# A change to a kernel

A Trainium2 kernel in raw Bass. Each change is traced through the code before it is run; then its result is given, and at the end why.

## The inputs

From the reference program:

~~~python
D_MODEL = 1024
BATCH = 1
SEQ = 256
DEPTH = 1
DEC_BATCH = 1
DEC_SEQ = 64
PAST_LEN = 512
CHUNK = 64
N_META = 16
Q_BLOCK = 128
M_HEADS = 4
M_DK = D_MODEL // M_HEADS
M_DV = D_MODEL // M_HEADS
M_QK = M_HEADS * M_DK
M_V = M_HEADS * M_DV
CONV_W = 4
A_HEADS = 8
NOPE_DIM = 128
ROPE_DIM = 64
V_HEAD = 128
Q_LORA = 3 * D_MODEL // 8
KV_LORA = D_MODEL // 4
ROPE_THETA = 10000.0
ATTN_SCALE = (NOPE_DIM + ROPE_DIM) ** -0.5
N_EXPERTS = 32
TOP_K = 4
D_FF = D_MODEL
SWIGLU_LIMIT = 7.0
SWIGLU_ALPHA = 1.702
MOE_BLOCK = 128
EPS = 1e-6
IN_SIZES = (2 * M_QK, M_V, M_V, M_HEADS, M_HEADS, Q_LORA, KV_LORA, ROPE_DIM, D_MODEL, D_MODEL)
IN_SPLITS = tuple(int(s) for s in np.cumsum(IN_SIZES)[:-1])
D_IN = int(sum(IN_SIZES))
kernel_name = 'hybrid_mlstm_mla_moe_stream_step'
~~~

The reference program's inputs, by name, type and shape:

~~~text
x_prompt: float32 [1, 256, 1024]
x_sample: float32 [1, 64, 1024]
cache_kv_latent: float32 [1, 1, 512, 256]
cache_k_rope: float32 [1, 1, 512, 64]
state_mlstm_C: float32 [1, 1, 4, 256, 256]
state_mlstm_n: float32 [1, 1, 4, 256]
state_mlstm_m: float32 [1, 1, 4]
state_conv: float32 [1, 1, 3, 2048]
meta_tokens: float32 [16, 1024]
g_mix_norm: float32 [1, 1024]
w_in: float32 [1, 1024, 6856]
b_if: float32 [1, 8]
w_conv: float32 [1, 4, 2048]
b_conv: float32 [1, 2048]
g_mh_norm: float32 [1, 1024]
w_proj_a: float32 [1, 1024, 1024]
g_q_norm: float32 [1, 384]
g_kv_norm: float32 [1, 256]
w_uq: float32 [1, 384, 1536]
w_uk: float32 [1, 256, 8, 128]
w_uv: float32 [1, 256, 8, 128]
w_proj_b: float32 [1, 1024, 1024]
w_out: float32 [1, 1024, 1024]
g_ffn_norm: float32 [1, 1024]
w_router: float32 [1, 1024, 32]
b_router: float32 [1, 32]
w_gate_up: float32 [1, 32, 1024, 2048]
b_gate_up: float32 [1, 32, 2048]
w_down: float32 [1, 32, 1024, 1024]
b_down: float32 [1, 32, 1024]
g_final_norm: float32 [1024]
~~~

## The kernel

This version passes the check below. Parts that the changes do not touch are left out, as marked.

~~~python
import concourse.bass as bass
import numpy as np
from concourse import mybir
from contextlib import ExitStack
F32 = mybir.dt.float32
I32 = mybir.dt.int32
U32 = mybir.dt.uint32
ALU = mybir.AluOpType
ACT = mybir.ActivationFunctionType
AX = mybir.AxisListType
D = 1024
KD = D // 128
TS, TM, TX = 64, 16, 256
TP = TM + TX
NT = TS + TP
PAST = 512
ROWS = [(0, 128), (128, 128), (256, NT - 256)]
CHUNKS = [(0, 64), (64, 16)] + [(80 + 64 * c, 64) for c in range(4)]
# ... lines 19 to 21 left out
NE, TOPK, BLK = 32, 4, 64
MAXB = NE + NT * TOPK // BLK
NB1 = MAXB + 2
SCALE = float(np.float32((NOPE + ROPE) ** -0.5))
EPS = 1e-6
LIMIT, ALPHA = 7.0, 1.702
NEG = -1e30
CONST_AT = {}
_at = 0
for _name, _n in [("ident", 128), ("ones", 128), ("below", 128), ("cos", NT), ("sin", NT), ("swap", 64),
                  ("mask", NT), ("sel", 4 * 128), ("expert", NE), ("block", NB1), ("lane", 1),
# ... lines 33 to 36 left out
def constants():
    c = np.zeros((128, CONST_N), np.float32)
    def put(name, a):
        o, n = CONST_AT[name]
        c[:a.shape[0], o:o + n] = a
    put("ident", np.eye(128))
    put("ones", np.ones((128, 128)))
    put("below", np.triu(np.ones((128, 128)), 1))
    half = ROPE // 2
    pos = np.concatenate([TM + PAST + np.arange(TS), np.arange(TP)]).astype(np.float32)
    freq = np.float32(10000.0) ** (-np.arange(half, dtype=np.float32) / np.float32(half))
    ang = (pos[None, :] * freq[:, None].astype(np.float32)).astype(np.float32)
    put("cos", np.concatenate([np.cos(ang), np.cos(ang)]))
    put("sin", np.concatenate([-np.sin(ang), np.sin(ang)]))
    put("swap", np.roll(np.eye(ROPE), half, axis=0))
# ... lines 52 to 58 stand in the diff
    put("sel", sel.reshape(4, 512))
    put("expert", np.tile(np.arange(NE), (128, 1)))
    put("block", np.tile(np.arange(NB1), (128, 1)))
    p = np.arange(128)[:, None]
    put("lane", p % 32)
    put("slot", np.tile(np.arange(BLK), (128, 1)))
    put("thr", np.tile(np.array([-1] + [BLK * n for n in range(1, 6)]), (128, 1)))
    first = np.repeat([c0 for c0, _ in ROWS], TOPK)[None, :]
    put("tok4", TOPK * (first + p - NT))
    put("pad", np.concatenate([TOPK * NT + p % BLK, 2 * (TOPK * NT + p % BLK) + p // BLK,
                               np.where(p % BLK, 2 * NT, NT - 1)], axis=1))
# ... lines 70 to 73 left out
SLOT = 4096
UPSLOT, DNSLOT = [4, 5, 3, 0], [1, 2]
def by_chunk(pair, h, src):
    return [(pair[:, TS * h:TS * h + TS], src[:, 0:TS]),
            (pair[:, 2 * TS + TM * h:2 * TS + TM * h + TM], src[:, TS:TS + TM]),
            (pair[:, 2 * (TS + TM):2 * NT].rearrange("p (c h t) -> p c h t", c=4, h=2)[:, :, h, :],
             src[:, TS + TM:NT].rearrange("p (c t) -> p c t", c=4))]
FILL_AT = {"q": 0, "ql": 1, 0: 2, 3: 3, 5: 4, 6: 5}
FILL_MLA = [("qk", n) for n in range(1, 16)] + [("v", n) for n in range(8)]
def mla_fill(hp, at):
    n = 6 * hp + FILL_AT[at] if at in FILL_AT else len(FILL_MLA)
    return FILL_MLA[n] if n < len(FILL_MLA) else None
def mlstm_fill(c, s):
    if c < 2:
# ... lines 88 to 93 stand in the diff
    j += [("cq", 0), ("igfr",), ("cq", 1), ("cq", 2)]
    j += [("ckv", 0), ("ckv", 1)] + [("cacheT", t) for t in range(4)] + [("ssq",), ("ssk",), ("krs",)]
    j += [("qk", 0)]
    for hp in range(4):
# ... lines 98 to 100 left out
        if hp == 0:
            j += [("kvrow", t) for t in range(4)] + [("cols",)]
        j += [mla_fill(hp, "q")] + [("qrs", hp, h) for h in (0, 1)] + [("ql", hp, i) for i in range(4)]
        j += [mla_fill(hp, "ql")]
        for n in range(8):
# ... lines 106 to 109 left out
            if n >= 2:
                j += [("ol", hp, n - 2)]
            if 1 <= n <= 6:
                j += [("pT", hp, n - 1, p) for p in range(2 if n == 1 else 1)]
# ... lines 114 to 126 stand in the diff
        if c:
            j += [("hT", c - 1)]
    j += [("hT", 5), ("g", 0), ("g", 1)]
    for n in range(8):
# ... lines 131 to 141 left out
def build(nc, i, o, x_rows_dram, y_rows_dram):
    with ExitStack() as ctx:
        def sb(name, shape, dt=F32):
            return ctx.enter_context(nc.sbuf_tensor(name, shape, dt))
        def sem(name):
            return ctx.enter_context(nc.semaphore(name))
        ring = sb("ring", [128, 6 * SLOT])
        r_xt = sb("r_xt", [128, KD * NT])
        r_o = sb("r_o", [128, KD * NT])
        r_kv = sb("r_kv", [128, 3968])
        r_qk = sb("r_qk", [128, 16 * (NT + 3)])
        r_v = sb("r_v", [128, KD * NT])
        r_c = sb("r_c", [128, 4112])
        const = sb("const", [128, CONST_N])
        bgu = sb("bgu", [128, 512])
        vec_rows = sb("vec_rows", [128, 128])
        conv_rows = sb("conv_rows", [48, 128])
        vec = sb("vec", [128, 112])
        convst = sb("convst", [128, 3, 16])
        b_router_b = sb("b_router_b", [128, NE])
        u_pad = sb("u_pad", [128, 2, NT + 6])
        sig = sb("sig", [128, 2, NT + 3])
        tail = sb("tail", [128, 2, 3, 16])
        tailrow = sb("tailrow", [96, 128])
        ss = sb("ss", [128, 16])
# ... lines 167 to 174 stand in the diff
        def cst(name, rows=128):
            at, n = CONST_AT[name]
            return const[0:rows, at:at + n]
        def r3(ap, a):
            return ap.rearrange("p (a b) -> p a b", a=a)
        ident = cst("ident")
        scratch = ring[:, 4 * SLOT:6 * SLOT]
        x_rows = r3(scratch[:, 0:3072], 3)
        xn_rows = r3(scratch[:, 3072:6144], 3)
        bd_rows = r_v[0:NE, 0:1024]
        xT = r3(r_xt[:, :], KD)
        qk = r3(r_qk[:, :], 16)
        vT = r3(r_v[:, :], KD)
        oT = r3(ring[:, 3 * SLOT:3 * SLOT + KD * NT], KD)
# ... lines 189 to 194 left out
        sq = r3(r_v[:, 0:5 * NT], 5)
        w_if = r3(r_qk[:, 4880:4880 + 512], KD)
        kr_raw = r_v[0:64, 5 * NT:6 * NT]
        kr_tmp = r_v[0:64, 6 * NT:7 * NT]
# ... lines 199 to 213 stand in the diff
        qx = r3(scratch[0:64, 2688:3360], 2)
        olat = scratch[:, 3360:4704].rearrange("p (r h t) -> p r h t", r=2, h=2)
        prob = r3(scratch[:, 4704:5856], 2)
        pT = scratch[:, 5856:7136].rearrange("p (b k q) -> p b k q", b=2, k=5)
        ukT = scratch[:, 7136:7648].rearrange("p (h r) -> p h r", h=2)
        qtmp = scratch[0:64, 7648:7984]
        cache_row = r3(r_c[:, 0:1280], 4)
        cache_lat = r3(r_c[:, 1280:2304], 2)
        cache_kr = r_c[0:64, 2304:2816]
        ovT = r3(r_o[:, :], KD)
        mixed = r3(r_kv[:, 0:KD * NT], KD)
        x1 = r3(r_c[:, 0:3072], 3)
# ... lines 226 to 231 left out
        def small(n, rows=128):
# ... lines 233 to 235 left out
            return r_qk[0:rows, a:a + n]
# ... lines 237 to 279 left out
        def up_w(k):
            at = UPSLOT[k // 2] * SLOT + 2 * D * (k % 2)
            return ring[:, at:at + 2 * D]
        def y_turn(t, r):
            n = 3 * r + t
            at = 4 * SLOT + D * n if n < 8 else 3 * SLOT + D * (n - 8)
            return ring[0:ROWS[t][1], at:at + D]
        def dn_w(j):
            at = DNSLOT[j // 2] * SLOT + 2 * D * (j % 2)
            return ring[:, at:at + 2 * D].rearrange("p (h f) -> p h f", h=2)
# ... lines 290 to 292 left out
        bank_full = [sem(f"bank_full{b}") for b in range(8)]
        bank_free = [sem(f"bank_free{b}") for b in range(8)]
        def bank(name):
            return banks[JOB[name] % 8]
        def filled(eng, *name):
            n = JOB[name]
            eng.wait_ge(bank_full[n % 8], n // 8 + 1)
        def taken(eng, *name):
            n = JOB[name]
            eng.wait_ge(bank_free[n % 8], n // 8 + 1)
        ld_const, ld_vec, ld_mem, ld_late, ld_ident, ld_bgu = map(sem, (
            "ld_const", "ld_vec", "ld_mem", "ld_late", "ld_ident", "ld_bgu"))
        ld_x = [sem(f"ld_rows{t}") for t in range(3)]
        ld_cache, ld_x1, ld_C, stored_kv = sem("ld_cache"), sem("ld_x1"), sem("ld_C"), sem("stored_kv")
        slot_in = [sem(f"slot_in{n}") for n in range(4)]
        up_in = [sem(f"up_in{n}") for n in range(8)]
        dn_in = [sem(f"dn_in{n}") for n in range(4)]
        (rms_v, rms_s, xn_ready, cq_ready, kv_ready, kr_ready, low_v, low_s, conv_done, sig_ready, qk_ready,
         tail_done, pad_set, ones_set, n_set, lg_d, lg_a, gates_x, gates4, wprev_ready, e_ready, q_scaled, hs_v, hs_s,
         hn_ready, q_ready, pmax, pnorm, mix_a, x1_ss, x1_v, x1_s, x2_ready, chosen_set, gate_x, gate_e, moe_tab,
         stored, stored_c) = map(sem, (
             "rms_v", "rms_s", "xn_ready", "cq_ready", "kv_ready", "kr_ready", "low_v", "low_s", "conv_done",
             "sig_ready", "qk_ready", "tail_done", "pad_set", "ones_set", "n_set", "lg_d", "lg_a", "gates_x", "gates4",
             "wprev_ready", "e_ready", "q_scaled", "hs_v", "hs_s", "hn_ready", "q_ready", "pmax", "pnorm", "mix_a",
             "x1_ss", "x1_v", "x1_s", "x2_ready", "chosen_set", "gate_x", "gate_e", "moe_tab", "stored", "stored_c"))
        m_glu, gates_set, kr_in = sem("m_glu"), sem("gates_set"), sem("kr_in")
        w_if_set = sem("w_if_set")
        (m_xrow, m_gath, m_xg, m_gt, m_sig, m_hid, m_yrow, m_gate, m_up, m_down, m_store, m_dve, m_pick, m_turn, m_hidT,
         fin_v, fin_ss, fin_s, fin_out, all_out) = map(sem, (
             "m_xrow", "m_gath", "m_xg", "m_gt", "m_sig", "m_hid", "m_yrow", "m_gate", "m_up", "m_down", "m_store",
             "m_dve", "m_pick", "m_turn", "m_hidT", "fin_v", "fin_ss", "fin_s", "fin_out", "all_out"))
        m_rows_in, m_read = sem("m_rows_in"), sem("m_read")
        x_sent, yrow_free = sem("x_sent"), sem("yrow_free")
        nblkT_set, cmpT_set, gates_norm, tab_d, idx_set, table_clear, be_set, idx_now = map(sem, (
            "nblkT_set", "cmpT_set", "gates_norm", "tab_d", "idx_set", "table_clear", "be_set",
            "idx_now"))
        bd_full, bd_free, pool_goes = sem("bd_full"), sem("bd_free"), sem("pool_goes")
        fin_y = [sem(f"fin_y{n}") for n in range(12)]
        fin_sum = sem("fin_sum")
        dve_step, act_step = sem("dve_step"), sem("act_step")
# ... lines 333 to 338 left out
        for n in range(4):
            in_at[f"qk{n}"] = (512 * n, 512)
# ... lines 341 to 346 left out
        for name, p in PANELS:
            if name in in_at:
                at, n = in_at[name]
                PV[name] = r3(pslot(p, 8 * n), 8)
                loads[name] = [(PV[name], w_in[:, :, at:at + n])]
# ... lines 352 to 373 left out
        def _(sp):
# ... lines 375 to 380 left out
            def panel(name):
                slot = dict(PANELS)[name]
                for dst, src in loads[name]:
                    sp.dma_start(dst, src).then_inc(slot_in[slot], 16)
# ... lines 385 to 498 left out
        def _(pe):
            def begin(*name):
                n = JOB[name]
                if n >= 8:
                    pe.wait_ge(bank_free[n % 8], n // 8)
                return banks[n % 8]
            def end(ins, *name):
                ins.then_inc(bank_full[JOB[name] % 8], 1)
            def group(out, pairs, **kw):
                for n, (l, r) in enumerate(pairs):
                    ins = pe.matmul(out, l, r, start=(n == 0), stop=(n == len(pairs) - 1), **kw)
                return ins
            def turn(out, src):
                return pe.transpose(out, src, ident[0:src.shape[0], 0:src.shape[0]])
# ... lines 513 to 534 left out
            pe.wait_ge(w_if_set, 3)
            b = begin("igfr")
            for k in range(KD):
                for row, w in ((0, w_if[:, k, :]), (64, PV["kv"][:, k, 256:320])):
                    ins = pe.matmul(b[row:row + 64, 0:NT], w, xT[:, k, :], start=(k == 0), stop=(k == KD - 1),
                                    skip_group_check=True)
# ... lines 541 to 568 left out
            def keys_turned():
# ... lines 570 to 578 left out
                for c, (c0, m) in enumerate(CHUNKS):
                    for q, row in enumerate((R_A, R_DN, R_WK)):
                        at = 12 * c + 4 * q
                        ins = turn(b[0:m, at:at + 4], row[:, c0:c0 + m])
                end(ins, "cols")
            def values_out(hp):
                for c in range(6):
                    taken(pe, "ol", hp, c)
                for h in (0, 1):
                    b = begin("ov", hp, h)
                    at = 128 * (2 * hp + h)
# ... lines 590 to 592 left out
            for hp in range(4):
                b = begin("ukT", hp)
                for h in (0, 1):
                    for r in (0, 1):
                        at = 128 * (2 * hp + h)
# ... lines 598 to 601 left out
                for h in (0, 1):
                    at = 192 * (2 * (hp % 2) + h)
# ... lines 604 to 642 left out
                def turn_probs(hp, c):
# ... lines 644 to 646 left out
                    for p in range(sizes[-1][0] + 1):
                        b = begin("pT", hp, c, p)
                        for pp, k, n, _ in sizes:
                            if pp == p:
                                ins = turn(b[0:n, 128 * (k % 4):128 * (k % 4) + 2 * m], pr[:, 128 * k:128 * k + n])
                        end(ins, "pT", hp, c, p)
                def attend(hp, c):
                    u, m, sizes = 6 * hp + c, CHUNKS[c][1], key_tiles(c)
                    pt = pT[:, u % 2, :, :]
                    for p in range(sizes[-1][0] + 1):
                        taken(pe, "pT", hp, c, p)
                    b = begin("ol", hp, c)
                    for r in (0, 1):
                        ins = group(b[:, 128 * r:128 * r + 2 * m],
                                    [(row[0:n, 128 * r:128 * r + 128], pt[0:n, k, 0:2 * m]) for _, k, n, row in sizes])
                    end(ins, "ol", hp, c)
# ... lines 663 to 669 left out
                    if 1 <= c <= 6:
                        turn_probs(hp, c - 1)
                    fill(mla_fill(hp, c))
            values_out(3)
# ... lines 674 to 682 stand in the diff
            for n in range(8):
                taken(pe, "v", n)
            pe.wait_ge(qk_ready, 16)
            for hp in range(4):
                for h in (0, 1):
                    taken(pe, "ov", hp, h)
            def heads_turned(c):
# ... lines 690 to 698 stand in the diff
                for s in range(2):
                    b = begin("krow", c, s)
                    for k in range(4):
                        ins = turn(b[0:m, 128 * k:128 * k + 128], qk[:, 8 + 4 * s + k, q0:q0 + m])
                    end(ins, "krow", c, s)
                for s in range(2):
                    b = begin("vrow", c, s)
                    for k in range(4):
# ... lines 707 to 715 stand in the diff
                taken(pe, "s", c)
                for s in range(2):
                    taken(pe, "krow", c, s)
                    taken(pe, "vrow", c, s)
                if c == 0:
                    pe.wait_ge(ones_set, 1)
                    pe.wait_ge(ld_C, 16)
                    pe.wait_ge(n_set, 1)
# ... lines 724 to 741 stand in the diff
                    for n in range(8):
                        taken(pe, "upd", c, n)
                    b = begin("nT", c)
                    end(turn(b[0:8, 0:128], C[:, :, 256]), "nT", c)
# ... lines 746 to 750 left out
            for c in range(6):
                taken(pe, "hT", c)
# ... lines 753 to 757 left out
            def out_half(t, s):
                c0, m = ROWS[t]
                panel_here(pe, f"wo{s}")
                b = begin("out", t, s)
                end(group(b[0:m, :], [(mixed[:, k, c0:c0 + m], PV[f"wo{s}"][:, k, :]) for k in range(8)]), "out", t, s)
            def x2_turned(t):
                m = ROWS[t][1]
                pe.wait_ge(x2_ready, t + 1)
                for s in range(2):
                    b = begin("x2T", t, s)
                    for k in range(4):
                        ins = turn(b[:, m * k:m * k + m], x2[0:m, t, 128 * (4 * s + k):128 * (4 * s + k) + 128])
                    end(ins, "x2T", t, s)
# ... lines 771 to 785 left out
            def count(t):
                n = ROWS[t][1]
                pe.wait_ge(chosen_set, t + 1)
                pe.matmul(pos[:, NE * t:NE * t + NE], cst("below")[0:n, :], chosen[0:n, t, :], start=(t == 0), stop=True,
                          skip_group_check=True)
                ins = pe.matmul(pos[:, NE * (t + 1):4 * NE].rearrange("p (a e) -> p a e", e=NE), cst("ones")[0:n, :],
                                chosen[0:n, t:t + 1, :].broadcast_to([n, 3 - t, NE]), start=(t == 0), stop=(t == 2),
                                skip_group_check=True)
# ... lines 794 to 812 left out
            pairs = [(inslot[0:m, 4 * t + k, :], spread[0:m, 4 * t + k, :]) for t, (_, m) in enumerate(ROWS)
                     for k in range(4)]
            b = begin("tab")
            for n, (l, r) in enumerate(pairs):
                for half_ in range(2):
                    ins = pe.matmul(b[BLK * half_:BLK * half_ + BLK, 0:NB1], l, r, start=(n == 0), stop=(n == len(pairs) - 1),
                                    skip_group_check=True)
# ... lines 820 to 846 left out
            def bias(b):
# ... lines 848 to 923 left out
        def _(act):
            steps = [0]
            def step(ins):
                steps[0] += 1
                ins.then_inc(act_step, 1)
                act.wait_ge(act_step, steps[0])
            def take(ins, *name):
                n = JOB[name]
                ins.then_inc(bank_free[n % 8], 1)
                act.wait_ge(bank_free[n % 8], n // 8 + 1)
            def signal(ins, s, v):
                ins.then_inc(s, 1)
                act.wait_ge(s, v)
            def copy(out, src, scale=1.0):
                return act.activation(out, src, ACT.Copy, scale=scale)
            at = 0
            for name, n in (("g_mix_norm", 8), ("b_conv", 16), ("w_conv", 64), ("g_mh_norm", 8), ("g_q_norm", 3),
# ... lines 941 to 943 left out
                act.dma_start(vec_rows[at:at + n, :], flat.rearrange("(a b) -> a b", b=128)).then_inc(ld_vec, 16)
# ... lines 945 to 1023 left out
            for hp in range(4):
# ... lines 1025 to 1039 left out
                for c in range(7):
                    if c < 6:
# ... lines 1042 to 1045 left out
                        parts = [(0, PAST), (PAST, TS)] if c == 0 else [(0, CHUNKS[c][0] + m - TS)]
                        for p, (at, n) in enumerate(parts):
                            take(act.activation(prob[0:2 * m, u % 2, at:at + n], bank(("sc", hp, c, p))[0:2 * m, 0:n],
                                                ACT.Exp, bias=st[0:2 * m, u % 2, 3:4], scale=SCALE,
                                                accum_out=st[0:2 * m, u % 2, 4 + p:5 + p]), "sc", hp, c, p)
                    if c == 1 and hp:
                        values_out(hp - 1)
                    if c:
                        u, (c0, m) = 6 * hp + c - 1, CHUNKS[c - 1]
# ... lines 1055 to 1059 left out
                        if c == 1:
                            take(copy(pT[:, u % 2, 0:4, :], p), "pT", hp, 0, 0)
                            filled(act, "pT", hp, 0, 1)
                            take(copy(pT[0:64, u % 2, 4, :], bank(("pT", hp, 0, 1))[0:64, 0:128]), "pT", hp, 0, 1)
                        else:
                            f, rest = n // 128, n % 128
                            if f:
                                step(copy(pT[:, u % 2, 0:f, 0:2 * m], p[:, 0:f, 0:2 * m]))
                            take(copy(pT[0:rest, u % 2, f, 0:2 * m], p[0:rest, f, 0:2 * m]), "pT", hp, c - 1, 0)
                    fill(mla_fill(hp, c))
            values_out(3)
            for h in range(4):
                filled(act, "wi", h)
                take(copy(wib[:, h, :], bank(("wi", h))[:, 0:NT]), "wi", h)
                step(copy(wprev[:, h, 0:1], wib[:, h, 63:64]))
# ... lines 1075 to 1112 stand in the diff
                if c in (0, 5):
                    filled(act, "nT", c)
                    take(copy(nrow[:, c // 5, :], bank(("nT", c))[0:8, 0:128]), "nT", c)
            for n in range(8):
                fill(("g", n))
            def norm_x1(t):
                n = ROWS[t][1]
                taken(act, "out", t, 0)
                taken(act, "out", t, 1)
                signal(act.activation(x2[0:n, t, :], x1[0:n, t, :], ACT.Square, accum_out=ss[0:n, 8 + t:9 + t]),
                       x1_ss, t + 1)
                act.wait_ge(x1_v, t + 1)
                signal(act.activation(ss[0:n, 8 + t:9 + t], ss[0:n, 8 + t:9 + t], ACT.Sqrt), x1_s, t + 1)
            def x2_turned(t):
                c0, m = ROWS[t]
                for s in range(2):
                    filled(act, "x2T", t, s)
                    take(copy(x2T[:, 4 * s:4 * s + 4, c0:c0 + m],
# ... lines 1131 to 1134 left out
            for t, (_, n) in enumerate(ROWS):
                act.wait_ge(gate_x, t + 1)
                signal(act.activation(gate[0:n, t, 0:4], gate[0:n, t, 0:4], ACT.Exp, accum_out=gsum[0:n, t:t + 1]),
                       gate_e, t + 1)
            filled(act, "gT")
            take(copy(gateT, bank(("gT",))[0:NE, 0:NT]), "gT")
# ... lines 1141 to 1146 left out
            with act.Fori(0, nb) as b:
# ... lines 1148 to 1152 left out
                copy(hidT[:, :, :], banks[1][:, :].rearrange("p (j s) -> p j s", j=4)).then_inc(m_hidT, 1)
                act.wait_ge(m_down, 4 * b + 4)
                copy(yrow, banks[4][:, :]).then_inc(m_yrow, 1)
# ... lines 1156 to 1175 left out
        def _(dve):
            steps = [0]
            def step(ins):
                steps[0] += 1
                ins.then_inc(dve_step, 1)
                dve.wait_ge(dve_step, steps[0])
            def take(ins, *name):
                n = JOB[name]
                ins.then_inc(bank_free[n % 8], 1)
                dve.wait_ge(bank_free[n % 8], n // 8 + 1)
            def signal(ins, s, v):
                ins.then_inc(s, 1)
                dve.wait_ge(s, v)
            def ts(out, a, s1, op0, s2=None, op1=ALU.bypass):
                return dve.tensor_scalar(out, a, s1, s2, op0, op1)
            def tt(out, a, b, op):
                return dve.tensor_tensor(out, a, b, op)
            def stt(out, a, s, b, op0, op1):
                return dve.scalar_tensor_tensor(out=out, in0=a, scalar=s, in1=b, op0=op0, op1=op1)
# ... lines 1195 to 1222 left out
            step(tt(R_LF, R_B, R_MX, ALU.subtract))
            for c0, m in CHUNKS:
                s = slice(c0, c0 + m)
                step(dve.tensor_tensor_scan(R_B[:, s], cst("ones", 4)[:, 0:m], R_LF[:, s], 0.0, ALU.mult, ALU.add))
            step(tt(R_A, R_IG, R_B, ALU.subtract))
            for c, (c0, m) in enumerate(CHUNKS):
                s, e = slice(c0, c0 + m), slice(c0 + m - 1, c0 + m)
                step(dve.tensor_tensor_scan(R_MX[:, s], R_A[:, s], R_A[:, s], mst[:, c:c + 1], ALU.max, ALU.max))
                new = 8 if c == 0 else c + 1
                step(tt(mst[:, new:new + 1], R_B[:, e], R_MX[:, e], ALU.add))
                step(ts(R_WI[:, s], R_MX[:, s], mst[:, c:c + 1], ALU.subtract))
                step(ts(R_WK[:, s], R_A[:, s], R_MX[:, e], ALU.subtract))
            signal(tt(R_DN, R_B, R_MX, ALU.add), gates_x, 1)
            for n, (name, r, w) in enumerate((("ssq", rq, QL), ("ssk", rk, KVL))):
                filled(dve, name)
                ins = ts(r, bank((name,))[:, 0:NT], 1.0 / w, ALU.mult, EPS, ALU.add)
                take(ins, name)
                signal(ts(ss[:, 15:16], r[:, 0:1], 1.0, ALU.mult), low_v, n + 1)
            filled(dve, "krs")
            take(tt(kr_tmp, bank(("krs",))[0:64, 0:NT], cst("sin", 64), ALU.mult), "krs")
            step(tt(krT, kr_raw, cst("cos", 64), ALU.mult))
            signal(tt(krT, krT, kr_tmp, ALU.add), kr_ready, 1)
            dve.wait_ge(low_s, 1)
            step(dve.reciprocal(rk, rk))
            for n in range(2):
                signal(stt(lat[:, n, :], lat[:, n, :], vec[:, V_GKV + n:V_GKV + n + 1], rk, ALU.mult, ALU.mult),
                       kv_ready, n + 1)
            dve.wait_ge(low_s, 2)
            step(dve.reciprocal(rq, rq))
# ... lines 1252 to 1261 stand in the diff
                def w(j):
                    return vec[:, V_WCONV + 16 * j + n:V_WCONV + 16 * j + n + 1]
                step(ts(qk[:, n, :], u[:, 0:339], w(0), ALU.mult, vec[:, V_BCONV + n:V_BCONV + n + 1], ALU.add))
                for j in (1, 2):
                    step(stt(qk[:, n, :], u[:, j:j + 339], w(j), qk[:, n, :], ALU.mult, ALU.add))
                signal(stt(qk[:, n, :], u[:, 3:342], w(3), qk[:, n, :], ALU.mult, ALU.add), conv_done, n + 1)
                dve.wait_ge(sig_ready, n + 1)
                signal(stt(qk[:, n, :], qk[:, n, :], 1.0 if n < 8 else 1.0 / 16, sig[:, n % 2, :],
                           ALU.mult, ALU.mult), qk_ready, n + 1)
            def fill(name):
# ... lines 1272 to 1274 left out
                if kind == "qk":
# ... lines 1276 to 1278 left out
                elif kind == "o":
                    taken(dve, "o", n)
                    step(ts(oT[:, n, :], oT[:, n, :], vec[:, V_GMH + n:V_GMH + n + 1], ALU.mult))
                elif kind == "yb":
                    taken(dve, "g", 8 + n)
# ... lines 1284 to 1287 left out
                elif kind == "ya":
                    taken(dve, "g", n)
# ... lines 1290 to 1292 left out
            for hp in range(4):
# ... lines 1294 to 1312 left out
                for c in range(8):
                    if c < 6:
                        u, m = 6 * hp + c, CHUNKS[c][1]
                        s = st[0:2 * m, u % 2, :]
                        parts = [PAST, TS] if c == 0 else [CHUNKS[c][0] + m - TS]
# ... lines 1318 to 1322 left out
                        signal(ts(s[:, 3:4], s[:, 0:1], -SCALE, ALU.mult), pmax, u + 1)
                    if 1 <= c <= 6:
                        u, (c0, m) = 6 * hp + c - 1, CHUNKS[c - 1]
                        n = PAST + TS if c == 1 else c0 + m - TS
                        s = st[0:2 * m, u % 2, :]
                        for p in range(2 if c == 1 else 1):
                            taken(dve, "sc", hp, c - 1, p)
                        if c == 1:
                            step(tt(s[:, 4:5], s[:, 4:5], s[:, 5:6], ALU.add))
                        step(dve.reciprocal(s[:, 6:7], s[:, 4:5]))
                        signal(ts(prob[0:2 * m, u % 2, 0:n], prob[0:2 * m, u % 2, 0:n], s[:, 6:7], ALU.mult),
                               pnorm, u + 1)
                    if c >= 2:
                        c0, m = CHUNKS[c - 2]
                        filled(dve, "ol", hp, c - 2)
                        p = bank(("ol", hp, c - 2))[:, 0:256].rearrange("p (r q) -> p r q", r=2)[:, :, 0:2 * m]
                        for r in (0, 1):
                            ins = dve.tensor_copy(olat[:, r, :, c0:c0 + m],
                                                  p[:, r, :].rearrange("p (h t) -> p h t", h=2))
                            if r:
                                take(ins, "ol", hp, c - 2)
                            else:
# ... lines 1345 to 1369 stand in the diff
                    if h < 3:
                        step(ins)
                    else:
                        signal(ins, q_scaled, c + 1)
# ... lines 1374 to 1393 stand in the diff
                        take(dve.tensor_copy(C[:, n, :], p), "upd", c, n)
                    else:
# ... lines 1396 to 1409 stand in the diff
                    heads_out(c - 1)
            heads_out(5)
            for n in range(8):
                fill(("ya", n))
# ... lines 1414 to 1423 left out
            def norm_x1(t):
# ... lines 1425 to 1427 left out
                signal(ts(r, r, 1.0 / D, ALU.mult, EPS, ALU.add), x1_v, t + 1)
                dve.wait_ge(x1_s, t + 1)
                step(dve.reciprocal(r, r))
                signal(stt(x2[0:m, t, :], x1[0:m, t, :], r, g_ffn_b[0:m, :], ALU.mult, ALU.mult), x2_ready, t + 1)
# ... lines 1432 to 1465 left out
            step(dve.tensor_tensor_scan(pend, cst("ones")[:, 0:NE], nblk, 0.0, ALU.mult, ALU.add))
# ... lines 1467 to 1520 left out
            with dve.Fori(0, nb) as b:
                dve.wait_ge(m_gate, b + 1)
                ts(gt, banks[2][:, :], LIMIT, ALU.min).then_inc(m_gt, 1)
                ts(pick, lane, be[:, bass.ds(dve.snap(b + 1), 1)], ALU.is_equal).then_inc(m_pick, 1)
                dve.wait_ge(m_up, 8 * b + 8)
                ts(up, banks[3][:, :], LIMIT, ALU.min, -LIMIT, ALU.max).then_inc(m_read, 1)
# ... lines 1527 to 1531 left out
                stt(hid, up, 1.0, gt, ALU.add, ALU.mult).then_inc(m_hid, 1)
# ... lines 1533 to 1568 left out
        def _(pool):
            pool.memset(u_pad[:, :, 67:70], 0.0).then_inc(pad_set, 1)
            pool.memset(w_if, 0.0).then_inc(w_if_set, 1)
            panel_here(pool, "ifq")
            pool.wait_ge(w_if_set, 1)
            pool.tensor_copy(w_if[:, :, 0:4], PV["ifq"][:, :, 0:4]).then_inc(w_if_set, 1)
            pool.tensor_copy(w_if[:, :, 32:36], PV["ifq"][:, :, 4:8]).then_inc(w_if_set, 1)
            def store(dst, src, s=stored):
                pool.dma_start(dst, src).then_inc(s, 16)
            for t, (c0, m) in enumerate(KEYS):
                taken(pool, "kvrow", t)
# ... lines 1580 to 1583 left out
                    store(o["s_lat"][0, 0], kvrow[0:m, t, 0:256], stored_kv)
                    store(o["s_kr"][0, 0], kvrow[0:m, t, 256:320], stored_kv)
            for n in range(16):
                taken(pool, "qk", n)
# ... lines 1588 to 1594 stand in the diff
                store(o[name][0, 0].rearrange("j (c p) -> (j c) p", p=128), tailrow[48 * w:48 * w + 48, :])
            pool.wait_ge(gates_x, 1)
            for w, name in enumerate(("s_m", "p_m")):
                pool.dma_start(o[name][0].rearrange("b h -> h b"), mst[:, 8 - 2 * w:9 - 2 * w],
                               allow_slow_non_contiguous=True).then_inc(stored, 16)
            for c, w in ((0, "s"), (5, "p")):
                for n in range(8):
                    taken(pool, "upd", c, n)
                store(o[w + "_C"][0, 0].rearrange("h (b p) e -> p (h b) e", p=128), C[:, :, 0:256], stored_c)
                taken(pool, "nT", c)
# ... lines 1605 to 1671 left out
~~~

## The check

Each version is built for the chip and then run in the instruction-level simulator with its race detector on. The run must end, and the outputs must be finite and agree with the reference within bounds. A version can fail by a data race, a semaphore race, a deadlock, NaN or inf, wrong values, a read of memory that it has not written, or a refusal by the build. The simulator fills memory that was never written with NaN and refuses most reads of bytes that still belong to an earlier tile.

## Change 1, to the kernel above

~~~diff
--- before.py
+++ after.py
@@ -52,7 +52,7 @@
     mask = np.zeros((64, NT))
     for c0, n in CHUNKS:
         mask[:, c0:c0 + n] = np.where(np.arange(64)[:, None] <= np.arange(n)[None, :], 0.0, NEG)
-    put("mask", mask)
+    put("mask", np.concatenate([mask, mask]))
     sel = np.zeros((4, 4, 128))
     for h in range(4):
         sel[h, h] = 1
@@ -88,6 +88,11 @@
         return ("o", 4 * c + s)
     n = 2 * (c - 2) + s // 2
     return ("yb", n) if s % 2 else ("g", 8 + n)
+UPD = [0, 4, 1, 5, 2, 6, 3, 7]
+def at_heads(g, m):
+    return slice(64 * g, 64 * g + m)
+def both_heads(m):
+    return [slice(0, 128)] if m == 64 else [at_heads(0, m), at_heads(1, m)]
 def job_list():
     j = [("vecT",), ("convT",)]
     j += [("xT", t, s) for t in range(3) for s in range(2)]
@@ -114,13 +119,13 @@
             if mla_fill(hp, n):
                 j += [mla_fill(hp, n)]
     j += [("ov", 3, h) for h in (0, 1)]
-    j += [("wi", h) for h in range(4)] + [("mx", h) for h in range(4)] + [("convrow",)]
+    j += [("wi", h) for h in range(4)] + [("mx", p) for p in range(2)] + [("convrow",)]
     for c in range(6):
         j += [("krow", c, s) for s in range(2)] + [("vrow", c, s) for s in range(2)] + [("s", c)]
         j += [mlstm_fill(c, 0)]
-        j += [("num", c, h) for h in range(4)]
+        j += [("num", c, p) for p in range(2)]
         j += [mlstm_fill(c, 1)]
-        j += [("upd", c, i) for i in range(8)]
+        j += [("upd", c, i) for i in UPD]
         j += [mlstm_fill(c, 2), mlstm_fill(c, 3)]
         if c in (0, 5):
             j += [("nT", c)]
@@ -167,8 +172,8 @@
         b_if = sb("b_if", [36, 1])
         mst = sb("mst", [4, 16])
         wprev = sb("wprev", [128, 4, 6])
-        colT = sb("colT", [64, 6, 3, 4])
-        hs = sb("hs", [64, 8, 4])
+        colT = sb("colT", [128, 6, 3, 4])
+        hs = sb("hs", [128, 8, 2])
         nrow = sb("nrow", [8, 2, 128])
         st = sb("st", [128, 2, 8])
         wrow = sb("wrow", [4, 2, NT])
@@ -199,15 +204,15 @@
         rows4 = r3(r_o[0:4, :], 8)
         R_IG, R_LF, R_B, R_A, R_DN, R_WK = (rows4[:, n, :] for n in range(6))
         R_MX, R_WI = wrow[:, 0, :], wrow[:, 1, :]
-        krow = r3(scratch[0:64, 0:2048], 2)
-        vrow = r3(scratch[0:64, 2048:4104], 2)
-        emat = r3(scratch[0:64, 4104:5448], 4)
+        krow = r3(scratch[:, 0:1024], 2)
+        vrow = r3(scratch[:, 2048:3076], 2)
+        emat = r3(scratch[:, 4104:4776], 2)
         wib = r3(scratch[:, 5448:6792], 4)
-        sT = r3(scratch[0:64, 6792:7048], 4)
-        junk = scratch[0:64, 7048:7304]
-        wexp = r3(scratch[0:64, 7304:7560], 4)
+        sT = r3(scratch[:, 6792:6920], 2)
+        junk = scratch[:, 7048:7304]
+        wexp = r3(scratch[:, 7304:7432], 2)
         C = r3(r_c[:, 0:2056], 8)
-        num = r_c[0:64, 2056:4112].rearrange("p (b h e) -> p b h e", b=2, h=4)
+        num = r_c[:, 2056:3084].rearrange("p (b h e) -> p b h e", b=2, h=2)
         qn = r3(scratch[:, 0:672], 2)
         qlat = r3(scratch[:, 672:2016], 2)
         qr = scratch[0:64, 2016:2688]
@@ -674,9 +679,13 @@
             for h in range(4):
                 b = begin("wi", h)
                 end(group(b[:, 0:NT], [(cst("sel", 4)[:, 128 * h:128 * h + 128], R_WI)]), "wi", h)
-            for h in range(4):
-                b = begin("mx", h)
-                end(group(b[0:64, 0:NT], [(cst("sel", 4)[:, 128 * h:128 * h + 64], R_MX)]), "mx", h)
+            for p in range(2):
+                b = begin("mx", p)
+                for g in range(2):
+                    h = p + 2 * g
+                    ins = pe.matmul(b[64 * g:64 * g + 64, 0:NT], cst("sel", 4)[:, 128 * h:128 * h + 64], R_MX, start=True,
+                                    stop=True, skip_group_check=True)
+                end(ins, "mx", p)
             pe.wait_ge(tail_done, 16)
             b = begin("convrow")
             end(turn(b[0:96, 0:128], tail[:, :, :, :].rearrange("p a b c -> p (a b c)")), "convrow")
@@ -690,9 +699,15 @@
                 m = CHUNKS[c][1]
                 pe.wait_ge(hn_ready, c + 1)
                 b = begin("hT", c)
-                for k in range(8):
-                    ins = turn(b[:, 64 * k:64 * k + m],
-                               num[0:m, c % 2, k // 2, 128 * (k % 2):128 * (k % 2) + 128])
+                for k in range(4):
+                    src = num[:, c % 2, k // 2, 128 * (k % 2):128 * (k % 2) + 128]
+                    if m == 64:
+                        ins = turn(b[:, 128 * k:128 * k + 128], src)
+                    else:
+                        for g in range(2):
+                            rows = at_heads(g, m)
+                            ins = pe.transpose(b[:, 128 * k + 64 * g:128 * k + 64 * g + m], src[rows, :],
+                                               ident[rows, rows])
                 end(ins, "hT", c)
             for c, (c0, m) in enumerate(CHUNKS):
                 q0 = qcol(c0)
@@ -707,9 +722,13 @@
                         ins = turn(b[0:m, 128 * k:128 * k + 128], vT[:, 4 * s + k, c0:c0 + m])
                     end(ins, "vrow", c, s)
                 b = begin("s", c)
-                for h in range(4):
-                    ins = group(b[0:m, 64 * h:64 * h + m],
-                                [(qk[:, 8 + 2 * h + j, q0:q0 + m], qk[:, 2 * h + j, q0:q0 + m]) for j in range(2)])
+                for p in range(2):
+                    for j in range(2):
+                        for g in range(2):
+                            h = p + 2 * g
+                            ins = pe.matmul(b[at_heads(g, m), 64 * p:64 * p + m], qk[:, 8 + 2 * h + j, q0:q0 + m],
+                                            qk[:, 2 * h + j, q0:q0 + m], start=(j == 0), stop=(j == 1),
+                                            skip_group_check=True)
                 end(ins, "s", c)
                 fill(mlstm_fill(c, 0))
                 pe.wait_ge(q_scaled, c + 1)
@@ -724,18 +743,24 @@
                 else:
                     for n in range(8):
                         taken(pe, "upd", c - 1, n)
-                for h in range(4):
-                    b = begin("num", c, h)
-                    v = vrow[0:m, c % 2, 257 * h:257 * h + 257]
-                    pairs = [(sT[0:m, h, 0:m], v)]
-                    if c != 1:
-                        pairs += [(qk[:, 2 * h + j, q0:q0 + m], C[:, 2 * h + j, :]) for j in range(2)]
-                    end(group(b[0:m, 0:257], pairs), "num", c, h)
+                for p in range(2):
+                    b = begin("num", c, p)
+                    for g in range(2):
+                        rows = at_heads(g, m)
+                        ins = pe.matmul(b[rows, 0:257], sT[rows, p, 0:m], vrow[rows, c % 2, 257 * p:257 * p + 257],
+                                        start=True, stop=(c == 1), skip_group_check=True)
+                    for j in range(2 if c != 1 else 0):
+                        for g in range(2):
+                            k = 2 * (p + 2 * g) + j
+                            ins = pe.matmul(b[at_heads(g, m), 0:257], qk[:, k, q0:q0 + m], C[:, k, :], start=False,
+                                            stop=(j == 1), skip_group_check=True)
+                    end(ins, "num", c, p)
                 fill(mlstm_fill(c, 1))
-                for n in range(8):
+                for n in UPD:
                     b = begin("upd", c, n)
-                    end(group(b[:, 0:257], [(krow[0:m, c % 2, 128 * n:128 * n + 128],
-                                             vrow[0:m, c % 2, 257 * (n // 2):257 * (n // 2) + 257])]), "upd", c, n)
+                    rows, k = at_heads(n // 4, m), n % 4
+                    end(group(b[:, 0:257], [(krow[rows, c % 2, 128 * k:128 * k + 128],
+                                             vrow[rows, c % 2, 257 * (k // 2):257 * (k // 2) + 257])]), "upd", c, n)
                 fill(mlstm_fill(c, 2))
                 fill(mlstm_fill(c, 3))
                 if c in (0, 5):
@@ -1075,38 +1100,52 @@
                 signal(copy(wprev[:, h, 1:6], wib[:, h, 79:NT:64]), wprev_ready, h + 1)
             filled(act, "convrow")
             take(copy(tailrow[:, :], bank(("convrow",))[0:96, 0:128]), "convrow")
-            for h in range(4):
-                taken(act, "mx", h)
+            for p in range(2):
+                taken(act, "mx", p)
             taken(act, "cols")
             for c, (c0, m) in enumerate(CHUNKS):
                 if c:
                     taken(act, "s", c - 1)
-                for h in range(4):
-                    signal(act.activation(wexp[0:m, h, 0:m], emat[0:m, h, c0:c0 + m], ACT.Exp,
-                                          bias=colT[0:m, c, 0, h:h + 1]), e_ready, 4 * c + h + 1)
+                for p in range(2):
+                    for rows in both_heads(m):
+                        ins = act.activation(wexp[rows, p, 0:m], emat[rows, p, c0:c0 + m], ACT.Exp,
+                                             bias=colT[rows, c, 0, p:p + 1])
+                        if rows.stop > 64:
+                            signal(ins, e_ready, 2 * c + p + 1)
+                        else:
+                            step(ins)
                 if c >= 2:
                     filled(act, "upd", c - 2, 7)
                 for s in range(2):
                     filled(act, "krow", c, s)
                     p = bank(("krow", c, s))
-                    h = 2 * s
-                    step(copy(krow[0:m, c % 2, 256 * h:256 * h + 256], p[0:m, 0:256], colT[0:m, c, 2, h:h + 1]))
-                    take(copy(krow[0:m, c % 2, 256 * h + 256:256 * h + 512], p[0:m, 256:512],
-                              colT[0:m, c, 2, h + 1:h + 2]), "krow", c, s)
+                    h, rows = 2 * s, at_heads(s, m)
+                    step(copy(krow[rows, c % 2, 0:256], p[0:m, 0:256], colT[0:m, c, 2, h:h + 1]))
+                    take(copy(krow[rows, c % 2, 256:512], p[0:m, 256:512], colT[0:m, c, 2, h + 1:h + 2]), "krow", c, s)
                 for s in range(2):
                     filled(act, "vrow", c, s)
-                    v = vrow[0:m, c % 2, :].rearrange("p (h e) -> p h e", h=4)[:, 2 * s:2 * s + 2, 0:256]
+                    v = vrow[at_heads(s, m), c % 2, :].rearrange("p (h e) -> p h e", h=2)[:, :, 0:256]
                     take(copy(v, bank(("vrow", c, s))[0:m, :].rearrange("p (h e) -> p h e", h=2)), "vrow", c, s)
                 fill(mlstm_fill(c, 0))
                 if c >= 2:
                     filled(act, "hT", c - 2)
-                for h in range(4):
-                    filled(act, "num", c, h)
-                    p = bank(("num", c, h))
-                    step(act.activation(junk[0:m, 0:256], p[0:m, 0:256], ACT.Square, accum_out=hs[0:m, 0, h:h + 1]))
-                    take(copy(num[0:m, c % 2, h, :], p[0:m, 0:257]), "num", c, h)
-                act.wait_ge(hs_v, c + 1)
-                signal(act.activation(hs[0:m, 4, :], hs[0:m, 3, :], ACT.Sqrt), hs_s, c + 1)
+                for p in range(2):
+                    filled(act, "num", c, p)
+                    b = bank(("num", c, p))
+                    for rows in both_heads(m):
+                        step(act.activation(junk[rows, 0:256], b[rows, 0:256], ACT.Square, accum_out=hs[rows, 0, p:p + 1]))
+                        ins = copy(num[rows, c % 2, p, :], b[rows, 0:257])
+                        if rows.stop > 64:
+                            take(ins, "num", c, p)
+                        else:
+                            step(ins)
+                for rows in both_heads(m):
+                    act.wait_ge(hs_v, c + 1)
+                    ins = act.activation(hs[rows, 4, :], hs[rows, 3, :], ACT.Sqrt)
+                    if rows.stop > 64:
+                        signal(ins, hs_s, c + 1)
+                    else:
+                        step(ins)
                 fill(mlstm_fill(c, 1))
                 fill(mlstm_fill(c, 2))
                 fill(mlstm_fill(c, 3))
@@ -1252,10 +1291,15 @@
             def cols_out():
                 filled(dve, "cols")
                 p = bank(("cols",))
-                step(dve.tensor_copy(colT[:, 0, :, :], p[0:64, 0:12].rearrange("p (a b) -> p a b", a=3)))
-                step(dve.tensor_copy(colT[0:16, 1, :, :], p[0:16, 12:24].rearrange("p (a b) -> p a b", a=3)))
-                take(dve.tensor_copy(colT[:, 2:6, :, :], p[0:64, 24:72].rearrange("p (c a b) -> p c a b", c=4, a=3)),
-                     "cols")
+                def cols(c, g):
+                    m, at, heads = CHUNKS[c][1], 12 * c, slice(0, 4) if g == 0 else slice(2, 4)
+                    dst = colT[at_heads(g, m), c, :, 0:heads.stop - heads.start]
+                    return dve.tensor_copy(dst, p[0:m, at:at + 12].rearrange("p (a b) -> p a b", a=3)[:, :, heads])
+                for c in range(6):
+                    step(cols(c, 0))
+                    if c < 5:
+                        step(cols(c, 1))
+                take(cols(5, 1), "cols")
             def conv_silu(n):
                 taken(dve, "qk", n)
                 u = u_pad[:, n % 2, :]
@@ -1345,25 +1389,35 @@
                                 step(ins)
                     fill(mla_fill(hp, c))
             signal(dve.tensor_copy(C[:, :, 256], vec[:, V_N0:V_N0 + 8]), n_set, 1)
-            for h in range(4):
-                filled(dve, "mx", h)
-                take(stt(emat[:, h, :], bank(("mx", h))[0:64, 0:NT], -1.0, cst("mask", 64), ALU.mult, ALU.add),
-                     "mx", h)
+            for p in range(2):
+                filled(dve, "mx", p)
+                take(stt(emat[:, p, :], bank(("mx", p))[:, 0:NT], -1.0, cst("mask"), ALU.mult, ALU.add),
+                     "mx", p)
             def heads_out(c):
                 c0, m = CHUNKS[c]
                 filled(dve, "hT", c)
-                take(tt(oT[:, :, c0:c0 + m],
-                        bank(("hT", c))[:, :].rearrange("p (k t) -> p k t", k=8)[:, :, 0:m],
-                        oT[:, :, c0:c0 + m], ALU.mult), "hT", c)
+                p = bank(("hT", c))[:, :].rearrange("p (k g t) -> p k g t", k=4, g=2)
+                for g in range(2):
+                    o_ = oT[:, 4 * g:4 * g + 4, c0:c0 + m]
+                    ins = tt(o_, p[:, :, g, 0:m], o_, ALU.mult)
+                    if g == 0:
+                        step(ins)
+                    else:
+                        take(ins, "hT", c)
             dve.wait_ge(wprev_ready, 4)
             for c, (c0, m) in enumerate(CHUNKS):
                 q0 = qcol(c0)
                 if c:
-                    filled(dve, "num", c - 1, 3)
-                dve.wait_ge(e_ready, 4 * c + 4)
+                    filled(dve, "num", c - 1, 1)
+                dve.wait_ge(e_ready, 2 * c + 2)
                 filled(dve, "s", c)
-                take(tt(sT[0:m, :, 0:m], bank(("s", c))[0:m, 0:256].rearrange("p (h l) -> p h l", h=4)[:, :, 0:m],
-                        wexp[0:m, :, 0:m], ALU.mult), "s", c)
+                for rows in both_heads(m):
+                    ins = tt(sT[rows, :, 0:m], bank(("s", c))[rows, 0:128].rearrange("p (h l) -> p h l", h=2)[:, :, 0:m],
+                             wexp[rows, :, 0:m], ALU.mult)
+                    if rows.stop > 64:
+                        take(ins, "s", c)
+                    else:
+                        step(ins)
                 for h in range(4):
                     q = qk[:, 2 * h:2 * h + 2, q0:q0 + m]
                     ins = tt(q, q, wib[:, h:h + 1, c0:c0 + m].broadcast_to([128, 2, m]), ALU.mult)
@@ -1374,20 +1428,25 @@
                 if c == 2:
                     dve.wait_ge(stored_kv, 16 * 8)
                 fill(mlstm_fill(c, 0))
-                for h in range(4):
-                    taken(dve, "num", c, h)
-                qn_ = num[0:m, c % 2, :, 256]
-                step(stt(hs[0:m, 1, :], qn_, -1.0, qn_, ALU.mult, ALU.max))
-                step(tt(hs[0:m, 1, :], hs[0:m, 1, :], colT[0:m, c, 1, :], ALU.max))
-                step(dve.reciprocal(hs[0:m, 2, :], hs[0:m, 1, :]))
-                step(tt(hs[0:m, 3, :], hs[0:m, 2, :], hs[0:m, 2, :], ALU.mult))
-                step(tt(hs[0:m, 3, :], hs[0:m, 3, :], hs[0:m, 0, :], ALU.mult))
-                signal(ts(hs[0:m, 3, :], hs[0:m, 3, :], 1.0 / 256, ALU.mult, EPS, ALU.add), hs_v, c + 1)
+                for p in range(2):
+                    taken(dve, "num", c, p)
+                for rows in both_heads(m):
+                    qn_ = num[rows, c % 2, :, 256]
+                    step(stt(hs[rows, 1, :], qn_, -1.0, qn_, ALU.mult, ALU.max))
+                    step(tt(hs[rows, 1, :], hs[rows, 1, :], colT[rows, c, 1, 0:2], ALU.max))
+                    step(dve.reciprocal(hs[rows, 2, :], hs[rows, 1, :]))
+                    step(tt(hs[rows, 3, :], hs[rows, 2, :], hs[rows, 2, :], ALU.mult))
+                    step(tt(hs[rows, 3, :], hs[rows, 3, :], hs[rows, 0, :], ALU.mult))
+                    ins = ts(hs[rows, 3, :], hs[rows, 3, :], 1.0 / 256, ALU.mult, EPS, ALU.add)
+                    if rows.stop > 64:
+                        signal(ins, hs_v, c + 1)
+                    else:
+                        step(ins)
                 fill(mlstm_fill(c, 1))
                 if c == 1:
                     dve.wait_ge(stored_c, 16)
                     filled(dve, "nT", 0)
-                for n in range(8):
+                for n in UPD:
                     filled(dve, "upd", c, n)
                     p = bank(("upd", c, n))[:, 0:257]
                     if c == 1:
@@ -1396,14 +1455,15 @@
                         take(stt(C[:, n, :], C[:, n, :], wprev[:, n // 2, c:c + 1], p, ALU.mult, ALU.add),
                              "upd", c, n)
                 dve.wait_ge(hs_s, c + 1)
-                step(dve.reciprocal(hs[0:m, 5, :], hs[0:m, 4, :]))
-                step(tt(hs[0:m, 5, :], hs[0:m, 5, :], hs[0:m, 2, :], ALU.mult))
-                for h in range(4):
-                    ins = ts(num[0:m, c % 2, h, 0:256], num[0:m, c % 2, h, 0:256], hs[0:m, 5, h:h + 1], ALU.mult)
-                    if h < 3:
-                        step(ins)
-                    else:
-                        signal(ins, hn_ready, c + 1)
+                for rows in both_heads(m):
+                    step(dve.reciprocal(hs[rows, 5, :], hs[rows, 4, :]))
+                    step(tt(hs[rows, 5, :], hs[rows, 5, :], hs[rows, 2, :], ALU.mult))
+                    for p in range(2):
+                        ins = ts(num[rows, c % 2, p, 0:256], num[rows, c % 2, p, 0:256], hs[rows, 5, p:p + 1], ALU.mult)
+                        if p == 1 and rows.stop > 64:
+                            signal(ins, hn_ready, c + 1)
+                        else:
+                            step(ins)
                 fill(mlstm_fill(c, 2))
                 fill(mlstm_fill(c, 3))
                 if c:
@@ -1588,7 +1648,7 @@
                 pool.tensor_copy(tail[:, 0, :, n], u_pad[:, n % 2, 64:67])
                 pool.tensor_copy(tail[:, 1, :, n], u_pad[:, n % 2, 339:342]).then_inc(tail_done, 1)
             filled(pool, "ov", 3, 1)
-            ones = vrow.rearrange("p c (h e) -> p c h e", h=4)[:, :, :, 256]
+            ones = vrow.rearrange("p c (h e) -> p c h e", h=2)[:, :, :, 256]
             pool.memset(ones, 1.0).then_inc(ones_set, 1)
             taken(pool, "convrow")
             for w, name in enumerate(("s_conv", "p_conv")):
~~~

### Trace

1. Hunks in order.
 - `mask` is stacked to 128 rows, same width NT = 336.
 - `UPD`, `at_heads` and `both_heads` are new. `job_list` has 2 `mx`, 2 `num` per chunk, and `upd` in UPD order.
 - `colT` becomes [128,6,3,4] and `hs` [128,8,2].
 - `krow`, `vrow`, `emat`, `sT`, `junk`, `wexp` (scratch) and `num` (r_c) become 128 rows with half the columns.
 - PE: `mx`, `s` and `num` use two column tiles, `upd` uses row tiles, `hT` uses four wide transposes or eight small ones.
 - ACT: exp, krow, vrow, num and Sqrt are per row group. `e_ready` counts 2 per chunk.
 - DVE: `cols_out`, emat, heads_out, sT, denominators and normalising. Pool: `ones` with h=2.

2. Head mapping. Head h = p + 2g sits at partitions 64g, pair slot p. For s = g, `krow` gets heads 2s and 2s+1 at columns 0:256 and 256:512. `upd` n = 2h+j has n//4 = g and k = n%4 = 2p+j, so it reads `krow` at 128k and `vrow` at 257p. For n = 5: h = 2, g = 1, k = 1, p = 0, which is right. `num` uses `C[:, k, :]` with k = 2(p+2g)+j. For `hT`, oT's tile is 2h + half = 4g + k; `oT[:, 4 * g:4 * g + 4, ...]` takes `p[:, :, g, 0:m]`. The mapping agrees.

3. Columns. `cols` copies heads 0:4 to rows 0:m, and heads 2:4 to rows 64:64+m at columns 0:2. The exp bias `colT[rows, c, 0, p:p+1]` gives head p above and p+2 below. `krow` scales with `colT[0:m, c, 2, h:h+1]`, h up to 3, in rows 0:m, which hold all four. `colT[rows, c, 1, 0:2]` is written for both groups. For c = 1, rows 16:64 and 80:128 stay unwritten. Is there a reader? `both_heads(16)` gives 0:16 and 64:80 only, so none.

4. `mx` and emat. Two matmuls fill rows 0:64 and 64:128 of one bank with heads p and p+2, and the last carries the increment. The Trainium skill's TensorE page has matmuls finish in program order, so the first half is also done. `cst("mask")` has 128 rows after the `np.concatenate`. Before, rows 64:128 would have been zeros; `put` now writes them.

5. PSUM bits for `s`. The order at p = 0 is (j0,g0), (j0,g1), (j1,g0), (j1,g1). With m = 64, g0 owns quadrants 0-1 and g1 owns 2-3; with m = 16, quadrants 0 and 2. A start in one half leaves the other half's bits alone. At p = 1, start clears bits over p = 0's columns, but those groups are complete and data is not cleared. In `num`, start is on the sT matmul of each half, then `start=False` twice. At c = 1 `range(0)` is empty, so `ins` is the g = 1 sT matmul with stop=True. Both accumulate correctly.

6. Bank ring. PE's begin order must match the jobs: krow 2, vrow 2, s, fill, num 2, fill, upd 8, fills. UPD is used in `job_list`, PE and DVE alike. Could the shorter distance lock? The eight upd jobs need, in turn, krow 1, vrow 0, vrow 1, s, fill 0, num 0, num 1 and fill 1 to be freed. ACT frees krow, vrow and num, and DVE frees s, without needing any upd of this chunk. DVE signals `hs_v`, and ACT needs only that for `hs_s`, before each runs its fill 1. Fills 2 and 3 wait for the first upds, which DVE takes without needing fill 2. No cycle appears.

7. Counts. `e_ready` ends each chunk at 2c+2, the value DVE waits for; at c = 5 that is 12. For m = 64, stop = 128 > 64, one instruction signals. For m = 16, stops are 16 and 80: step, then signal. `hs_v`, `hs_s` and `hn_ready` each rise by one per chunk. `filled(act, "upd", c - 2, 7)` still names the last of UPD.

8. Reuse. sT has one buffer: DVE rewrites it after `filled(dve, "num", c - 1, 1)`, the last reader. wexp is rewritten after `taken(act, "s", c - 1)`, and that take is on DVE's second row group, with the first stepped. `num[c%2]` is rewritten after `filled(act, "hT", c - 2)`. ACT's `hs` writes at c come after PE's num(c), which needs DVE's sT(c), after DVE's previous chunk.

9. New bytes in rows 64:128. krow 0:1024 lies over qn and qlat, emat 4104:4776 over olat and prob, sT and junk over pT, junk and wexp over ukT. All were read by PE earlier in its queue, and each writer waits on a later bank fill; wexp is behind `taken(act, "mx", p)`. num 2056:3084 has upper rows over cache_lat, whose attention use precedes too. Pool's ones memset follows `filled(pool, "ov", 3, 1)`. Views in the left-out lines cannot be judged. Sizes check: 2·2·257 = 1028 for vrow and num, 2·336 = 672 for emat.

10. Operand starts. ACT and DVE copy from PSUM rows 0:m to SBUF rows 64:64+m; starts 0 and 64 are quadrant starts. Each two-SBUF-input DVE operation uses the same `rows` for both, so the Vector hang condition is not met. `stt(emat…)` has one PSUM input. Transposes at rows 64:80 use `ident[rows, rows]`, a 16×16 identity on the same partitions.

11. Row tiles. `num` puts sT row tiles 0 and 64 in one bank but in different quadrants. `upd` alternates row tiles, and neighbours go to different banks. What of `hT` at c = 1? The eight transposes alternate source rows 0:16 and 64:80, each writing all 128 partitions of one bank, with no wait between. The Trainium skill's PSUM page says two TensorE writes from different row tiles into one bank and quadrant can collide on the chip. On silicon this is a real exposure. Logically the writes go to disjoint columns (128k and 128k+64) in one queue, completing in order, so the values are right. Whether the simulator's detector treats same-engine row tiles as a conflict is not shown by the code.

12. Weighing. Mapping, counts, reuse and bits close. The riskiest new access is `ins = pe.transpose(b[:, 128 * k + 64 * g:128 * k + 64 * g + m], src[rows, :],` at chunk 1. Its data dependence closes with `pe.wait_ge(hn_ready, c + 1)` and `end(ins, "hT", c)`, but the row-tile overlap remains the chief doubt, and would be a bank conflict if flagged. In a check that keeps PE's queue in order, a pass is forecast.

Verdict before the run: it passes the check (chance of passing: 68 in 100).

### Result

The version failed with a data race.

~~~text
PsumBankConflict: PSUM bank conflict (core 0): PE WRITE(bank0) and the earlier PE WRITE(bank0) both use PSUM bank 0, partitions 0-31, and nothing orders them: the earlier instruction is PE instruction #913 and engine PE is only synchronized with PE instructions through #891. PSUM collision: two Tensor Engine matmuls from different row tiles (stationary operands at SBUF partitions 0 and 64, tiling mode 32x128) write the same PSUM bank quadrant (partitions 0-127 and 0-127) without ordering. The PE array runs different row tiles of one tiling mode concurrently; on trn2 this is NRT error 1004 (PSUM_COLLISION) at 4 or more fp32 columns per matmul and silently wrong sums at 1-2 columns.
Prior Instruction I-1747 :  PE Matmult wait:S[bank_free0]>=31 out=[dt.float32@bank0_set:[[512, 128], [1, 16]]] in=[dt.float32@const_set:[[2141, 16], [1, 16]], dt.float32@r_c_set+2570:[[4112, 16], [1, 128]]] start_tensor_calc=True stop_tensor_calc=True is_transpose=True tile_size=(32, 128) tile_position=(0, 0) 
Current Instruction I-1748 :  PE Matmult out=[dt.float32@bank0_set+64:[[512, 128], [1, 16]]] in=[dt.float32@const_set+137088:[[2141, 16], [1, 16]], dt.float32@r_c_set+265738:[[4112, 16], [1, 128]]] start_tensor_calc=True stop_tensor_calc=True is_transpose=True tile_size=(32, 128) tile_position=(64, 0) 
~~~

## Trying a fix

Step 11 found this: in `hT` at chunk 1, I-1747 reads `num` at partition 0 and I-1748 at partition 64, and both write bank0 on partitions 0-127. The repair here orders the two row tiles by a completion wait inside PE; queue order is not enough.

~~~diff
--- before.py
+++ after.py
@@ -336,4 +336,5 @@
         fin_sum = sem("fin_sum")
         dve_step, act_step = sem("dve_step"), sem("act_step")
+        half_turned = sem("half_turned")
         def pslot(slot, n):
             return ring[:, slot * SLOT:slot * SLOT + n]
@@ -700,10 +701,13 @@
                 pe.wait_ge(hn_ready, c + 1)
                 b = begin("hT", c)
-                for k in range(4):
-                    src = num[:, c % 2, k // 2, 128 * (k % 2):128 * (k % 2) + 128]
-                    if m == 64:
-                        ins = turn(b[:, 128 * k:128 * k + 128], src)
-                    else:
-                        for g in range(2):
+                for g in range(1 if m == 64 else 2):
+                    if g:
+                        ins.then_inc(half_turned, 1)
+                        pe.wait_ge(half_turned, 1)
+                    for k in range(4):
+                        src = num[:, c % 2, k // 2, 128 * (k % 2):128 * (k % 2) + 128]
+                        if m == 64:
+                            ins = turn(b[:, 128 * k:128 * k + 128], src)
+                        else:
                             rows = at_heads(g, m)
                             ins = pe.transpose(b[:, 128 * k + 64 * g:128 * k + 64 * g + m], src[rows, :],
~~~

Only chunk 1 has m = 16, so `half_turned` rises once, on the fourth transpose from partition 0, and PE waits for 1 before the first from partition 64. Those four write disjoint columns, and `end` still signals the last. One semaphore is added, which likely fits. `num` writes its row tiles to different quadrants, and neighbouring `upd` jobs use different banks. A later fault in left-out lines remains the main risk. Chance of passing: 85 in 100.

The patched version passed the check.

The run confirms the order: chunk 1's second four transposes now wait for the completion of the first four, and the check passes. It was not run on a chip. The patch cures the fault with only the order that this pair of row tiles needs. It gives up the overlap of the two halves of `hT` at chunk 1; the wide transposes for m = 64 stay. The printed code shows no other place to mend.

## Why change 1 failed

The deciding rule is in the message and on the Trainium skill's PSUM page: different row tiles of one tiling mode must not write one bank and quadrant without order between them, and disjoint columns do not help. Before the change `num[0:m, ...]` started every such transpose at partition 0, in one row tile, so queue order was enough. The fault is one of the chip too: the page measured its error at 4 or more columns.

The trace in hindsight. Step 11 found the place, the rule and the missing wait, then set them aside: "Logically the writes go to disjoint columns (128k and 128k+64) in one queue, completing in order, so the values are right." It had just called the overlap a real exposure on silicon, yet it took completion in program order as enough for right values. The PSUM page it cited rules out that comfort: it reports error 1004 for such a pair of writers at 4 or more columns, and these write 16. Step 12 then forecast a pass on a check that keeps the queue in order, although the check includes a race detector. The patched version keeps the small transposes and adds the completion wait that step 11 had noted as absent.

Step 10 closed `ident[rows, rows]` as a 16×16 identity on matching partitions without noting that this start selects the other row tile.

Step 1 is wrong on one view, without effect on the result: `junk` gets 128 rows but keeps its 256 columns, 7048 to 7304, so it is not halved.

To carry over. When a change splits PE work over partition halves, list for each pair with no completion wait between them the start partition of the operands and the bank and quadrants of the output. Two row tiles of one tiling mode writing one bank and quadrant need a completion wait or an explicit drain between them, even at disjoint columns on one queue.
